# A change to a kernel

A Trainium2 kernel in Tile for eight cores. Each change is traced through the code before it is run; then its result is given, and at the end why.

## The inputs

From the reference program:

~~~python
D_MODEL = 1024
BATCH = 1
SEQ = 2048
DEPTH = 1
D_MIX = D_MODEL
D_MLSTM = D_MIX // 2
D_RWKV = D_MIX - D_MLSTM
MLSTM_HEADS = 4
MLSTM_HEAD_DIM = D_MLSTM // MLSTM_HEADS
MLSTM_CHUNK = 128
CONV_WIDTH = 4
RWKV_HEAD_DIM = 64
RWKV_HEADS = D_RWKV // RWKV_HEAD_DIM
DECAY_LORA = 64
ICLR_LORA = 64
GATE_LORA = 128
D_IN_MLSTM = 4 * D_MLSTM + 2 * MLSTM_HEADS
D_IN_RWKV = 3 * D_RWKV + DECAY_LORA + ICLR_LORA + GATE_LORA
D_IN = D_IN_MLSTM + D_IN_RWKV
D_FF = -(-8 * D_MODEL // (3 * 256)) * 256
MEM_TOKENS = 256
XATTN_HEADS = 4
XATTN_HEAD_DIM = D_MODEL // XATTN_HEADS
EPS = 1e-6
RWKV_LN_EPS = 64e-5
kernel_name = 'hybrid_mlstm_rwkv7_memxattn_block'
~~~

The reference program's inputs, by name, type and shape, before any split over the cores:

~~~text
x: bfloat16 [1, 2048, 1024]
mem: bfloat16 [1, 256, 1024]
norm_mix: bfloat16 [1, 1024]
w_in: bfloat16 [1, 1024, 3848]
mlstm_conv: bfloat16 [1, 4, 1024]
mlstm_i_bias: bfloat16 [1, 4]
mlstm_f_bias: bfloat16 [1, 4]
mlstm_norm: bfloat16 [1, 512]
rwkv_mu: bfloat16 [1, 1792]
rwkv_w0: bfloat16 [1, 512]
rwkv_w_up: bfloat16 [1, 64, 512]
rwkv_a0: bfloat16 [1, 512]
rwkv_a_up: bfloat16 [1, 64, 512]
rwkv_g_up: bfloat16 [1, 128, 512]
rwkv_k_k: bfloat16 [1, 512]
rwkv_k_a: bfloat16 [1, 512]
rwkv_r_k: bfloat16 [1, 8, 64]
rwkv_ln_w: bfloat16 [1, 512]
rwkv_ln_b: bfloat16 [1, 512]
w_mix_out: bfloat16 [1, 1024, 1024]
norm_xattn: bfloat16 [1, 1024]
norm_mem: bfloat16 [1, 1024]
xattn_wq: bfloat16 [1, 1024, 1024]
xattn_wkv: bfloat16 [1, 1024, 2048]
xattn_wo: bfloat16 [1, 1024, 1024]
norm_ffn: bfloat16 [1, 1024]
ffn_w_gate: bfloat16 [1, 1024, 2816]
ffn_w_up: bfloat16 [1, 1024, 2816]
ffn_w_down: bfloat16 [1, 2816, 1024]
norm_final: bfloat16 [1024]
~~~

## The kernel

This version passes the check below. Parts that the changes do not touch are left out, as marked.

~~~python
import math
import concourse.bass as bass
import concourse.tile as tile
from concourse import mybir
BF = mybir.dt.bfloat16
F32 = mybir.dt.float32
F32R = mybir.dt.float32r
H = mybir.dt.float16
ALU = mybir.AluOpType
AF = mybir.ActivationFunctionType
AX = mybir.AxisListType
PSUM = bass.MemoryType.PSUM
# ... lines 13 to 19 left out
KT = 8
# ... lines 21 to 37 left out
def bc(ap, shape):
    return ap.broadcast_to(shape)
class Arena:
    def __init__(self, pool, size):
        self.pool, self.size, self.used, self.n = pool, size, [], 0
    def __call__(self, shape, dtype, name, top=False):
        n = 1
        for d_ in shape[1:]:
# ... lines 46 to 59 left out
        t = self.pool.tile(shape, dtype, name=f"{name}_{self.n}", tag=f"{name}_{self.n}", offset=off)
# ... lines 61 to 64 left out
    def fits(self, shape, dtype):
        n = 1
        for d_ in shape[1:]:
# ... lines 68 to 80 left out
def kernel(tc, ins, outs):
    nc = tc.nc
    V, S, G, PE, SY = nc.vector, nc.scalar, nc.gpsimd, nc.tensor, nc.sync
# ... lines 84 to 96 left out
    with es:
        consts = es.enter_context(tc.tile_pool(name="consts", bufs=1))
        psn = {"a": 2, "b": 2, "c": 2, "m": 2}
        ps = es.enter_context(tc.tile_pool(name="ps", bufs=2, space=PSUM))
        work = es.enter_context(tc.tile_pool(name="work", bufs=2))
# ... lines 102 to 107 left out
        def evac(dst, src, pat="SV"):
            evn[pat] = evn.get(pat, -1) + 1
            if pat[evn[pat] % len(pat)] == "S":
                S.copy(dst, src)
            else:
                V.tensor_copy(dst, src)
        def weave(main, fill=()):
            main, fill = list(main), list(fill)
            n_turn = 0
            while main:
# ... lines 118 to 120 left out
                for lst in (main, fill):
# ... lines 122 to 132 left out
        identf = consts.tile([128, 128], F32, name="identf")
        G.memset(identf[:], 1.0)
        G.affine_select(identf[:], identf[:], pattern=[[-1, 128]], compare_op=ALU.is_equal, fill=0.0, base=0, channel_multiplier=1)
        ident = consts.tile([128, 128], H, name="ident")
        V.tensor_copy(ident[:], identf[:])
        identb = consts.tile([128, 128], BF, name="identb")
        V.tensor_copy(identb[:], identf[:])
        prow = consts.tile([32, 128], BF, name="prow")
# ... lines 141 to 146 left out
        WC = 192 + 256 + 512 + 8
        O_R, O_L, O_Q, O_V, O_G = 0, 192, 448, 704, 960
        wA0 = A([128, KT, WC], BF, "wA")
        wA = A([128, KT, WC], H, "wAf")
        uT = A([128, KT, 3 + T], BF, "uT")
        def load_w(o, start, n):
            SY.dma_start(out=wA0[:, :, o : o + n], in_=wcols(start, n))
        load_w(O_L, RB + 1536, 256)
        load_w(O_G, 2048, 8)
        epst = consts.tile([128, 1], F32, name="epst")
        V.memset(epst[:], EPS)
        dum = consts.tile([128, 1], F32, name="dum")
        S.activation(dum[:], epst[:], AF.Sqrt)
        xg = [A([128, 4, D], BF, "xt") for _ in range(4)]
        def load_x(i, eng):
            eng.dma_start(out=xg[i][:], in_=x[i * 512 : (i + 1) * 512, :].rearrange("(i p) d -> p i d", p=128))
        load_x(0, SY)
        for j in range(3):
# ... lines 165 to 170 stand in the diff
        P_CQ, P_CK = 10, 14
        V.memset(prw[:], 0.0)
        rowv = consts.tile([128, 128 + 64 + 64 + 2], BF, name="rows")
        rows = rowv
        G.dma_start(out=prw[P_MUL0 : P_MUL0 + 2, :], in_=mu[1536:1792].rearrange("(a p) -> a p", p=128))
        pidg = G.partition_id()
        headg = G.snap(pidg // 2)
        for h2 in range(2):
            G.dma_start(out=prw[0:3, 64 * h2 : 64 * h2 + 64], in_=mu[0:1536].rearrange("(j n) -> j n", n=512)[:, bass.ds(pidg * 64, 64)])
        for c_, nm in ((P_W0, "rwkv_w0"), (P_A0, "rwkv_a0"), (P_KK, "rwkv_k_k"), (P_KA, "rwkv_k_a")):
            G.dma_start(out=prw[c_ : c_ + 1, :].rearrange("a (h n) -> a h n", h=2), in_=ins[nm][0:1, :].unsqueeze(1).broadcast_to([1, 2, 64]))
        G.dma_start(out=prw[P_RK : P_RK + 1, :].rearrange("a (h n) -> a h n", h=2), in_=ins["rwkv_r_k"][0].unsqueeze(1).broadcast_to([1, 2, 64]))
        with tc.high_priority():
            pgm = pb("m", BF)
            PE.transpose(pgm[:, 0:8], prow[0:8, :], identb[0:8, 0:8])
            gmixf = consts.tile([128, KT], F32, name="gmixf")
            V.tensor_copy(gmixf[:], pgm[:, 0:8])
            for k in range(KT):
                V.tensor_scalar(wA[:, k, O_L:O_Q], wA0[:, k, O_L:O_Q], gmixf[:, k : k + 1], None, ALU.mult)
            V.tensor_tensor(wA[:, :, O_G : O_G + 8], wA0[:, :, O_G : O_G + 8], bc(gmixf[:].unsqueeze(2), [128, KT, 8]), ALU.mult)
            PF = 274
            pay = A([128, PF], F32, "pay")
            payh = pay[:].bitcast(H)
# ... lines 194 to 199 left out
            S.activation(ss2[:, 1, :], ss2[:, 0, :], AF.Sqrt, scale=1.0 / D, bias=epst[:])
            V.reciprocal(pay[:, 272:274], ss2[:, 1, :])
            for i in range(2):
# ... lines 203 to 207 left out
                evac(uo[:, :, i * 128 : (i + 1) * 128], pt[:].rearrange("p (k t) -> p k t", k=KT), "VS")
# ... lines 209 to 211 left out
                    PE.matmul(p[:, m * 256 : (m + 1) * 256], wA[:, k, O_L + m * 128 : O_L + (m + 1) * 128], uo[:, k, :], start=(k == 0), stop=(k == KT - 1))
            S.copy(payh[:, 0:512], p[:])
            p = pf("b")
            for i in range(2):
                for k in range(KT):
                    PE.matmul(p[:, 8 * i : 8 * i + 8], uo[:, k, i * 128 : (i + 1) * 128], wA[:, k, O_G : O_G + 8], start=(k == 0), stop=(k == KT - 1))
            V.tensor_copy(pay[:, 256:272], p[:, 0:16])
            payr = A([128, 8, PF], F32, "payr")
            with tc.collective(replica_groups=GROUPS, shared_outs=[payr[:]], sems=1) as cc:
                (recv,) = cc.sems
                inc = cc.remote_dma_broadcast_einops(payr[:], pay[:], remote_sem=recv, repeat="R p f -> S p R f")
                cc.wait_inc(recv, inc, acquire=[payr[:]])
        payrh = payr[:].rearrange("p r f -> p (r f)").bitcast(H).rearrange("p (r f) -> p r f", r=8)
        pida = S.partition_id()
# ... lines 226 to 239 stand in the diff
        S.dma_start(out=memt[:], in_=mem.rearrange("(i p) d -> p i d", p=128))
        conv = ins["mlstm_conv"][0]
        G.dma_start(out=prw[P_CQ : P_CQ + 4, :], in_=conv[:, bass.ds(headg * 128, 128)])
        G.dma_start(out=prw[P_CK : P_CK + 4, :], in_=conv[:, bass.ds(512 + headg * 128, 128)])
        lup = consts.tile([128, 64], BF, name="lup")
        G.tensor_copy(lup[0:1, 0:1], payh[0:1, 0:1])
        G.dma_start(out=lup[0:64, :], in_=ins["rwkv_w_up"][0])
        G.tensor_copy(lup[64:65, 0:1], payh[64:65, 0:1])
        G.dma_start(out=lup[64:128, :], in_=ins["rwkv_a_up"][0])
        gup = consts.tile([128, 64], BF, name="gup")
        G.tensor_copy(gup[0:1, 0:1], payh[0:1, 0:1])
        G.dma_start(out=gup[:], in_=ins["rwkv_g_up"][0])
        G.tensor_copy(rows[0:1, 0 : 1], payh[0:1, 0:1])
        G.dma_start(out=rows[:, 0:128], in_=ins["mlstm_norm"][0].partition_broadcast(128))
        G.tensor_copy(rows[0:1, 128 : 129], payh[0:1, 0:1])
        G.dma_start(out=rows[:, 128:192], in_=ins["rwkv_ln_w"][0].partition_broadcast(128))
        G.tensor_copy(rows[0:1, 192 : 193], payh[0:1, 0:1])
        G.dma_start(out=rows[:, 192:256], in_=ins["rwkv_ln_b"][0].partition_broadcast(128))
        G.tensor_copy(rows[0:1, 256 : 257], payh[0:1, 0:1])
        G.dma_start(out=rows[:, 256:257], in_=ins["mlstm_i_bias"][0].partition_broadcast(128))
        G.tensor_copy(rows[0:1, 257 : 258], payh[0:1, 0:1])
        G.dma_start(out=rows[:, 257:258], in_=ins["mlstm_f_bias"][0].partition_broadcast(128))
        G.tensor_copy(prw[32:56, 0:1], payh[32:56, 0:1])
# ... lines 263 to 309 stand in the diff
        V.tensor_copy(pr[:], pgm[:, 0:64])
        gxf = lambda j: pr[:, 32 + 8 * j : 40 + 8 * j]
        rk2 = consts.tile([128, 2], BF, name="rk2")
        V.memset(rk2[:], 0.0)
        V.tensor_copy(rk2[0:64, 0:1], pr[0:64, P_RK : P_RK + 1])
        V.tensor_copy(rk2[64:128, 1:2], pr[64:128, P_RK : P_RK + 1])
        om = consts.tile([128, 10], F32, name="om")
        V.tensor_scalar(om[:], pr[:, 0:10], -1.0, 1.0, ALU.mult, ALU.add)
        hp = consts.tile([128, 8], F32, name="hp")
        V.tensor_scalar(hp[:, 0:2], pr[:, P_W0 : P_W0 + 2], 0.5, None, ALU.mult)
        V.tensor_scalar(hp[:, 2:3], pr[:, P_KA : P_KA + 1], 0.5, None, ALU.mult)
        V.tensor_scalar(hp[:, 3:4], pr[:, P_KA : P_KA + 1], -0.5, 1.0, ALU.mult, ALU.add)
        mdiag = A([128, 2, 2, 128], H, "mdiag")
# ... lines 323 to 326 left out
        for k in range(KT):
            V.tensor_scalar(wA[:, k, 0:O_L], wA0[:, k, 0:O_L], gmixf[:, k : k + 1], None, ALU.mult)
# ... lines 329 to 332 left out
        def xpose(i):
# ... lines 334 to 336 left out
            evac(uT[:, :, 3 + i * 128 : 3 + (i + 1) * 128], pt[:].rearrange("p (k t) -> p k t", k=KT), "SV")
# ... lines 338 to 346 left out
        with tc.high_priority():
            rsg = consts.tile([128, 16], F32, name="rsg")
            V.tensor_copy(rsg[:].rearrange("p (r i) -> p r i", r=8), payr[:, :, 272:274])
            for pc in range(2):
                pR = pf("m")
                for hb in range(2):
                    b = 2 * pc + hb
                    for c in range(4):
                        PE.matmul(pR[64 * hb : 64 * hb + 64, c * 128 : (c + 1) * 128], bc(rsg[:, 4 * b + c : 4 * b + c + 1], [128, 64]), identf[:], start=True, stop=True)
                S.copy(R2[:, pc, :], pR[:])
# ... lines 357 to 362 left out
        A.free(wA0, *xg)
# ... lines 364 to 369 left out
        for k in range(KT):
            V.tensor_scalar(wA[:, k, O_Q:O_G], wA0[:, k, O_Q:O_G], gmixf[:, k : k + 1], None, ALU.mult)
# ... lines 372 to 384 left out
        for m, zz in ((0, zl0), (1, zl1)):
            for b in range(4):
                p = pf("a")
                s0 = 2 * b
                zv = payrh[:, :, m * 256 : (m + 1) * 256]
# ... lines 390 to 400 left out
            if m == 1:
                V.tensor_scalar(zz[:], zz[:], 0.5, 0.5, ALU.mult, ALU.add)
# ... lines 403 to 407 left out
        def rms_cols(src_sb, rsb, col_):
            sq_ = work.tile([128, D], H, name="nsq", bufs=1)
            S.activation(sq_[:], src_sb, AF.Square, accum_out=rsb[:, col_ : col_ + 1])
            V.tensor_scalar(rsb[:, col_ + 1 : col_ + 2], rsb[:, col_ : col_ + 1], 1.0 / D, EPS, ALU.mult, ALU.add)
            rsq(rsb[:, col_ + 2 : col_ + 3], rsb[:, col_ + 1 : col_ + 2])
            return rsb[:, col_ + 2 : col_ + 3]
        def norm_t(dst, src_sb, g_ap, rsb, col_, tag):
# ... lines 415 to 420 left out
            V.tensor_tensor(dst, pt_[:].rearrange("p (k t) -> p k t", k=KT), bc(g_ap.unsqueeze(2), [128, KT, 128]), ALU.mult)
        def mem_thread(pt_):
            kvs = A([128, 512], H, "kvs")
            mT = A([128, KT, 256], H, "mT")
            rsm = A([128, 8], F32, "rsmm")
            for i in range(2):
                norm_t(mT[:, :, i * 128 : (i + 1) * 128], memt[:, i], gxf(0), rsm, 3 * i, pt_)
                yield
            p = pf(pt_)
            for k in range(KT):
                PE.matmul(p[:, 0:256], wkv[:, k, 0:128], mT[:, k, :], start=(k == 0), stop=(k == KT - 1))
            S.copy(kvs[:, 0:256], p[:, 0:256])
            yield
            p = pf(pt_)
            for m in range(2):
                for k in range(KT):
                    PE.matmul(p[:, m * 128 : (m + 1) * 128], mT[:, k, m * 128 : (m + 1) * 128], wkv[:, k, 128:256], start=(k == 0), stop=(k == KT - 1))
            S.copy(kvs[:, 256:512], p[:, 0:256])
            with tc.collective(replica_groups=GROUPS, shared_outs=[kvr[:]], sems=1) as cc:
                (recv,) = cc.sems
                inc = cc.remote_dma_broadcast_einops(kvr[:], kvs[:], remote_sem=recv, repeat="R p f -> S p R f")
                cc.wait_inc(recv, inc, acquire=[kvr[:]])
            A.free(wkv, mT, memt, kvs, rsm)
            yield
        def ml_proj():
# ... lines 446 to 449 left out
            v1 = A([128, 8, 129], H, "v1")
            so = A([128, 8, 128], H, "so")
            qk = A([128, 2, 1024], H, "qk")
            sh["v1"], sh["so"], sh["qk"] = v1, so, qk
            rsh5 = A([128, 8], F32, "rsh5")
            V.tensor_scalar(rsh5[:], rsh[:], 0.5, None, ALU.mult)
            V.memset(v1[:, :, 128:129], 1.0)
# ... lines 457 to 467 left out
            for c in range(8):
# ... lines 469 to 471 left out
                S.activation(v1[:, c, 0:128], p[:, 0:128], AF.Copy, scale=rsh[:, c : c + 1])
                S.activation(so[:, c, :], p[:, 128:256], AF.Tanh, scale=rsh5[:, c : c + 1])
                yield
            A.free(uT, wA, R2, Rh, rsh, rsh5)
            for m in range(2):
                for b in range(2):
# ... lines 478 to 482 left out
                    V.scalar_tensor_tensor(qk[:, m, b * 512 : (b + 1) * 512], th[:], 1.0, p[:], ALU.add, ALU.mult)
                    yield
            A.free(zq, cdiag)
        def ml_gates():
            gw = A([128, 12, 16], F32, "gw")
            bf2 = A([128, 2], F32, "bf2")
            V.tensor_copy(bf2[:], rows[:, 256:258])
            for g_ in range(2):
                gsrc = payr[:, :, 256:272].rearrange("p r (i g) -> p r i g", i=2)[:, :, :, bass.ds(4 * g_ + headv, 1)].rearrange("p r i g -> p r (i g)")
                V.tensor_scalar(gw[:, g_, :].rearrange("p (r i) -> p r i", r=8), gsrc, bf2[:, g_ : g_ + 1], None, ALU.add)
            V.scalar_tensor_tensor(gw[:, 2, :], gw[:, 1, :], -1.0, gw[:, 1, :], ALU.mult, ALU.max)
            S.activation(gw[:, 3, :], gw[:, 2, :], AF.Exp, scale=-1.0)
            S.activation(gw[:, 2, :], gw[:, 3, :], AF.Ln, bias=1.0)
            V.scalar_tensor_tensor(gw[:, 3, :], gw[:, 1, :], 0.0, gw[:, 2, :], ALU.min, ALU.subtract)
            pq = pf("m")
            PE.matmul(pq[:, 0:16], triu[:], gw[:, 3, :], start=True, stop=True)
            PE.matmul(pq[:, 16:32], onesf[:], gw[:, 3, :], start=True, stop=True)
# ... lines 500 to 503 left out
            V.tensor_tensor_scan(tot[:, 1:17], onesf[:, 0:16], tots[:], 0.0, ALU.mult, ALU.add)
            V.tensor_tensor(gw[:, 4, :], pq[:, 0:16], tot[:, 0:16], ALU.add)
            V.tensor_tensor(gw[:, 5, :], gw[:, 0, :], gw[:, 4, :], ALU.subtract)
# ... lines 507 to 512 left out
            V.tensor_tensor_scan(pm[:], onesf[0:16, :], eT[:], -3.0e38, ALU.mult, ALU.max)
# ... lines 514 to 517 left out
            PE.matmul(px[:, 0:16], onesf[0:16, :], dg[:], start=True, stop=True)
# ... lines 519 to 522 left out
            V.tensor_tensor_scan(mx[:, 1:17], onesf[:, 0:16], cmx[:], 0.0, ALU.mult, ALU.max)
            yield
            py = pf("m")
            PE.matmul(py[0:16, 0:1], mx[0:1, 0:16], onesf[0:1, 0:1], start=True, stop=True)
# ... lines 527 to 534 left out
            V.tensor_tensor(gw[:, 6, :], mx[:, 0:16], gw[:, 10, :], ALU.subtract)
            V.scalar_tensor_tensor(gw[:, 7, :], gw[:, 4, :], -1.0, gw[:, 10, :], ALU.mult, ALU.subtract)
            V.tensor_tensor(gw[:, 8, :], gw[:, 5, :], mx[:, 1:17], ALU.subtract)
            V.tensor_tensor(gw[:, 9, :], mx[:, 0:16], mx[:, 1:17], ALU.subtract)
# ... lines 539 to 541 left out
            SY.dma_start(out=md[:].flatten().rearrange("(c t) -> c t", c=16), in_=mt[:])
            mb = A([128, 8, 128], F32, "mb")
            SY.dma_start(out=mb[:].rearrange("p c t -> p (c t)"), in_=md[bass.ds(half, 1), :].rearrange("a t -> (a t)").partition_broadcast(128))
            gh = A([128, 12, 8], F32, "gh")
            SY.dma_start(out=gh[:], in_=gw[:, :, bass.ds(half * 8, 8)])
            sh["gh"], sh["mb"] = gh, mb
            A.free(payr, pay, gw, bf2, tot, tots, eT, pm, dg, mx, cmx, mpv, mt)
            yield
        def ml_core():
            gh, mb, v1, so, qk = (sh[n_] for n_ in ("gh", "mb", "v1", "so", "qk"))
            ktm = A([128, 8, 128], H, "ktm")
            pk = pb("m")
            for c in range(8):
                PE.transpose(pk[:, c * 128 : (c + 1) * 128], qk[:, 1, c * 128 : (c + 1) * 128], ident[:])
# ... lines 556 to 562 stand in the diff
                p = pf("m")
                PE.matmul(p[:, 0:129], ktm[:, c, :], vw[:, c, :], start=True, stop=True)
                V.scalar_tensor_tensor(cloc[:, c + 1, :], cloc[:, c, :], gh[:, 9, c : c + 1], p[:, 0:129], ALU.mult, ALU.add)
                yield
            call = A([128, 9, 130], F32, "call")
            V.memset(call[:, 0, :], 0.0)
            csend = A([128, 130], F32, "csend")
            V.memset(csend[:, 129:130], 0.0)
            V.tensor_copy(csend[:, 0:129], cloc[:, 8, :])
            with tc.collective(replica_groups=GROUPS, shared_outs=[call[:, 1:9, :]], sems=1) as cc:
# ... lines 573 to 578 stand in the diff
            G.dma_start(out=c0[:].unsqueeze(1), in_=call[:, bass.ds(slot, 1), :])
            fc = A([128, 8], F32, "fc")
            V.tensor_scalar(fc[:], gh[:, 11, :], gh[:, 11, 0:1], None, ALU.subtract)
            S.activation(fc[:], fc[:], AF.Exp, scale=-1.0)
            cb = A([128, 8, 129], H, "cb")
            SC = 128 ** -0.5
            sint = A([128, 8], F32, "sint")
            V.tensor_scalar(sint[:], gh[:, 6, :], SC, None, ALU.mult)
            hm = A([128, 8, 129], F32, "hm")
            for c in range(8):
                V.scalar_tensor_tensor(cb[:, c, :], c0[:, 0:129], fc[:, c : c + 1], cloc[:, c, :], ALU.mult, ALU.add)
            yield
            for c in range(8):
                p = pf("m")
                PE.matmul(p[:, 0:128], qk[:, 1, c * 128 : (c + 1) * 128], qk[:, 0, c * 128 : (c + 1) * 128], start=True, stop=True)
                ex = work.tile([128, 128], F32, name="ex", bufs=2)
                V.scalar_tensor_tensor(ex[:], mb[:, c, :], gh[:, 5, c : c + 1], maskbig[:], ALU.subtract, ALU.max)
# ... lines 596 to 599 left out
                PE.matmul(p2[:, 0:129], pT[:], v1[:, c, :], start=True, stop=True)
                PE.matmul(p2[:, 256:385], qk[:, 0, c * 128 : (c + 1) * 128], cb[:, c, :], start=True, stop=True)
                S.activation(hm[:, c, :], p2[:, 256:385], AF.Copy, scale=sint[:, c : c + 1])
                V.tensor_tensor(hm[:, c, :], hm[:, c, :], p2[:, 0:129], ALU.add)
                yield
            st = A([128, 6, 8], F32, "mst")
            V.scalar_tensor_tensor(st[:, 0, :], hm[:, :, 128], -1.0, hm[:, :, 128], ALU.mult, ALU.max)
            V.tensor_tensor(st[:, 0, :], st[:, 0, :], gh[:, 7, :], ALU.max)
            V.reciprocal(st[:, 1, :], st[:, 0, :])
            hsq = A([128, 8, 128], F32, "hsq")
            V.tensor_tensor(hsq[:], hm[:, :, 0:128], hm[:, :, 0:128], ALU.mult)
            V.tensor_reduce(st[:, 2, :], hsq[:], AX.X, ALU.add)
            V.tensor_tensor(st[:, 3, :], st[:, 1, :], st[:, 1, :], ALU.mult)
            V.tensor_tensor(st[:, 3, :], st[:, 3, :], st[:, 2, :], ALU.mult)
            V.tensor_scalar(st[:, 3, :], st[:, 3, :], 1.0 / 128, EPS, ALU.mult, ALU.add)
            rsq(st[:, 3, :], st[:, 3, :])
            V.tensor_tensor(st[:, 4, :], st[:, 3, :], st[:, 1, :], ALU.mult)
# ... lines 617 to 623 stand in the diff
            with tc.collective(replica_groups=GROUPS, shared_outs=[ymr[:]], sems=1) as cc:
                (s0,) = cc.sems
                i0 = cc.remote_dma_broadcast_einops(ymr[:], ym[:], remote_sem=s0, rearrange="R p S f -> S p R f")
                cc.wait_inc(s0, i0, acquire=[ymr[:]])
            yield
        sh = {}
        def chain(*gens):
            for g_ in gens:
                yield from g_
        C1 = -0.5 * math.exp(-0.5)
        AR = [A([128, 4, 2, 128], F32R, "AR") for _ in range(2)]
        Bf = [A([128, 4, 128], F32R, "Bf") for _ in range(2)]
        Kf = [A([128, 4, 128], F32R, "Kf") for _ in range(2)]
        A0 = [A([128, 4, 128], H, "A0") for _ in range(2)]
# ... lines 638 to 646 left out
        def mixes(pc):
            for j in (1, 0, 2):
                a = work.tile([128, 512], H, name="rmix")
                V.tensor_scalar(a[:], zr[:, j, pc, 1:513], om[:, P_MUR + j : P_MUR + j + 1], None, ALU.mult)
                V.scalar_tensor_tensor(rkv[:, j, pc], zr[:, j, pc, 0:512], pr[:, P_MUR + j : P_MUR + j + 1], a[:], ALU.mult, ALU.add)
        def kknorm(pc):
# ... lines 653 to 656 left out
            PE.matmul(pn[:], bm64c[:], k2[:], start=True, stop=True)
# ... lines 658 to 662 left out
        def elem(pc):
# ... lines 664 to 675 left out
            S.activation(lwf, pw[:], AF.Tanh, scale=0.5, bias=hp[:, 0:1])
            V.tensor_scalar(lwf, lwf, C1, C1, ALU.mult, ALU.add)
            yield
            aa = work.tile([128, 512], F32, name="aa", bufs=1)
            S.activation(aa[:], pa[:], AF.Tanh, scale=0.5, bias=hp[:, 1:2])
            cum = work.tile([128, 4, 128], F32, name="cum", tag="f1")
            cumf = cum[:].rearrange("p c t -> p (c t)")
            V.tensor_tensor_scan(cumf, rst[:].rearrange("p c t -> p (c t)"), lwf, 0.0, ALU.mult, ALU.add)
# ... lines 684 to 687 left out
            V.tensor_tensor(dcy[:, pc, :, 3:4], cum[:, :, 127:128], cum[:, :, 63:64], ALU.subtract)
            S.activation(dcy[:, pc, :, 2:4], dcy[:, pc, :, 2:4], AF.Exp)
            V.tensor_tensor(cum[:], cum[:], bc(dcy[:, pc, :, 0:1], [128, 4, 128]), ALU.subtract)
            V.tensor_tensor(lw[:], cum[:], lw[:], ALU.subtract)
# ... lines 692 to 695 left out
            c4 = lambda t_: t_.rearrange("p (c t) -> p c t", c=4)
            d0 = bc(dcy[:, pc, :, 2:3], [128, 4, 128])
            d1 = bc(dcy[:, pc, :, 3:4], [128, 4, 128])
# ... lines 699 to 712 left out
            V.tensor_scalar(kpf[:], aa[:], hp[:, 2:3], hp[:, 3:4], ALU.mult, ALU.add)
# ... lines 714 to 719 left out
            V.tensor_scalar(aa[:], aa[:], 0.5, 0.5, ALU.mult, ALU.add)
# ... lines 721 to 728 left out
        tm, tmask, WU, QT, MT, Gd = ([None] * 4 for _ in range(6))
        def block(b, tag):
# ... lines 731 to 734 left out
            RH = A([128, 4, 64], H, "RH")
            done.add(f"s{b}")
            P0 = 64 * hb
            tm[b] = A([128, 4, 4, 64], H, "tm")
            tmask[b] = A([128, 4, 4, 128], H, "tmask")
            WU[b] = A([128, 4, 128], H, "WU")
            QT[b] = A([64, 4, 128], H, "QT")
            MT[b] = A([64, 4, 64], H, "MT")
            Gd[b] = A([64, 4, 64], F32, "Gd")
            sl = slice(P0, P0 + 64)
            idh = ident[sl, sl]
            p = pb(tag)
            for c in range(4):
                srcs = (A0[pc][sl, c, :], Bh[pc][sl, c, :], Kh[pc][sl, c, :], rkv[sl, 2, pc, c * 128 : (c + 1) * 128])
# ... lines 749 to 755 stand in the diff
                p = pf(tag)
# ... lines 757 to 763 stand in the diff
            V.tensor_tensor(NL[:], pl[:].rearrange("p (c t) -> p c t", c=4), bc(lows[:].unsqueeze(1), [128, 4, 128]), ALU.mult)
            for l in range(3):
                (V if l == 0 else G).tensor_tensor(NM[:, l], NL[:], bc(masks4[:, l, :].unsqueeze(1), [128, 4, 128]), ALU.mult)
            V.tensor_tensor(DX[:, 0], tmask[b][:, 0:4, 0, :], bc(bm16T[:].unsqueeze(1), [128, 4, 128]), ALU.mult)
            V.tensor_tensor(DX[:, 1], DX[:, 0], bc(ident[:].unsqueeze(1), [128, 4, 128]), ALU.add)
            Dk = NM[:, 0]
            DTk = DX[:, 0]
            XT = DX[:, 1]
            yield
            for step in range(3):
                last = step == 2
                pd = pf(tag)
                for c in range(4):
                    PE.matmul(pd[:, c * 128 : (c + 1) * 128], DTk[:, c, :], Dk[:, c, :], start=True, stop=True)
                if not last:
                    pdt = pf(tag)
                    for c in range(4):
# ... lines 781 to 790 stand in the diff
                px_ = pf(tag)
                for c in range(4):
# ... lines 793 to 806 stand in the diff
                yield
                pp = pf(tag)
# ... lines 809 to 815 stand in the diff
                    PE.matmul(px_[:, c * 128 : (c + 1) * 128], X[:, c, :], Pm[:, c, :], start=True, stop=False)
                    PE.matmul(px_[:, c * 128 : (c + 1) * 128], ident[:], XT[:, c, :], start=False, stop=True)
                yield
                if not last:
                    pxx = pf(tag)
                    for c in range(4):
# ... lines 822 to 858 stand in the diff
            for c in range(4):
                ch = 4 * b + c
                PE.matmul(pm_[0:64, c * 128 : c * 128 + 64], WU[b][:, c, 0:64], tm[b][:, c, 1, :], start=True, stop=True)
                PE.matmul(pm_[0:64, c * 128 + 64 : c * 128 + 128], tm[b][:, c, 1, :], WU[b][:, c, 64:128], start=True, stop=False)
                PE.matmul(pm_[0:64, c * 128 + 64 : c * 128 + 128], tm[b][:, c, 2, :], tm[b][:, c, 3, :], start=False, stop=True)
                PE.matmul(pq_[0:64, c * 128 : (c + 1) * 128], WU[b][:, c, 0:64], tmask[b][:, c, 1, :], start=True, stop=False)
                PE.matmul(pq_[0:64, c * 128 : (c + 1) * 128], idh, R0[pc][sl, c, :], start=False, stop=True)
            pmv = pm_[0:64, :].rearrange("p (c x j) -> p c x j", c=4, x=2)
            S.copy(MT[b][:, 0:4, :], pmv[:, :, 0, :])
            V.tensor_copy(Gd[b][:, 0:4, :], pmv[:, :, 1, :])
            S.copy(QT[b][:, 0:4, :], pq_[0:64, :].rearrange("p (c t) -> p c t", c=4))
            A.free(*pnt, NM, DX, RH)
            yield
# ... lines 872 to 877 left out
        def states(lo, hi, tag):
            for c in range(lo, hi):
# ... lines 880 to 885 left out
                V.scalar_tensor_tensor(SG[:, c % 2, :], Sf[:, c, :], dsc[:, c : c + 1], Gd[c // 4][:, c % 4, :], ALU.mult, ALU.add)
                V.tensor_tensor(Sb[:, c + 1, :], p[0:64, 0:64], SG[:, c % 2, :], ALU.add)
                V.tensor_tensor(Sf[:, c + 1, :], p[0:64, 0:64], SG[:, c % 2, :], ALU.add)
                yield
        def outy(pc, tag, lo, hi):
# ... lines 891 to 897 left out
            for q_ in range(2):
                V.tensor_tensor(bon[:, 4 * q_ : 4 * q_ + 4], tm[2 * pc + q_][:, :, 3, :], bc(sts[:, 4, 4 * q_ : 4 * q_ + 4].unsqueeze(2), [128, 4, 64]), ALU.mult)
            G.tensor_tensor(bon[:], bon[:], bc(rows[:, 192:256].unsqueeze(1), [128, 8, 64]), ALU.add)
# ... lines 901 to 904 left out
            for c8 in range(8):
                c = 8 * pc + c8
                o = slice(c8 * 64, c8 * 64 + 64)
                PE.matmul(py_[:, o], tmask[c // 4][:, c % 4, 1, :], WU[c // 4][:, c % 4, 64:128], start=True, stop=False)
                PE.matmul(py_[:, o], tmask[c // 4][:, c % 4, 3, :], tm[c // 4][:, c % 4, 3, :], start=False, stop=False)
# ... lines 910 to 916 left out
            V.tensor_reduce(sts[:, 0, :], yv, AX.X, ALU.add)
            V.tensor_scalar(sts[:, 1, :], sts[:, 0, :], 1.0 / 64, None, ALU.mult)
            yc = work.tile([128, 8, 64], F32, name="yc", bufs=1, tag="yc")
            V.tensor_tensor(yc[:], yv, bc(sts[:, 1, :].unsqueeze(2), [128, 8, 64]), ALU.subtract)
            S.activation(y2[:], yc[:], AF.Square)
            yield
            V.tensor_reduce(sts[:, 2, :], y2[:], AX.X, ALU.add)
            V.tensor_scalar(sts[:, 3, :], sts[:, 2, :], 1.0 / 64, 64e-5, ALU.mult, ALU.add)
            rsq(sts[:, 3, :], sts[:, 3, :])
            V.tensor_tensor(yc[:], yc[:], bc(rows[:, 128:192].unsqueeze(1), [128, 8, 64]), ALU.mult)
            yield
            V.tensor_tensor(yc[:], yc[:], bc(sts[:, 3, :].unsqueeze(2), [128, 8, 64]), ALU.mult)
            V.tensor_tensor(yc[:], yc[:], bon[:], ALU.add)
# ... lines 930 to 948 left out
        def loader():
            def get(shape, dt, nm):
                while not A.fits(shape, dt) or A.room() < reserve[0]:
                    yield
                sbd["_"] = A(shape, dt, nm, top=True)
            yield from until(lambda: {"ml", "s2", "s3"} <= done)
# ... lines 955 to 958 left out
            for nm, src in (("wmix", "w_mix_out"), ("wq", "xattn_wq"), ("wo", "xattn_wo")):
                sbd[nm] = []
                for k4 in range(4):
                    yield from get([128, 2, D], BF, nm)
                    w_ = sbd["_"]
                    SY.dma_start(out=w_[:], in_=ins[src][0].rearrange("(k p) n -> p k n", p=128)[:, 2 * k4 : 2 * k4 + 2, :])
# ... lines 965 to 983 left out
        def stage_b(i, tag):
# ... lines 985 to 987 left out
            wmix, xo, h, uC, rsm = (sbd[n_] for n_ in ("wmix", "xo", "h", "uC", "rsm"))
# ... lines 989 to 996 left out
            for n in range(2):
# ... lines 998 to 1000 left out
                V.tensor_tensor(h[:, i, n * 512 : (n + 1) * 512], p[:], xo[:, i, n * 512 : (n + 1) * 512], ALU.add)
# ... lines 1002 to 1009 left out
            for g_ in range(2):
# ... lines 1011 to 1014 left out
                evac(qT[:, 4 * g_ : 4 * g_ + 4, :].rearrange("p m t -> p (m t)"), p[:])
# ... lines 1016 to 1018 left out
            for g_ in range(2):
# ... lines 1020 to 1029 left out
                for hh in range(2):
                    hd = 2 * g_ + hh
                    S.activation(ee[:, hh], p[:, hh * 256 : (hh + 1) * 256], AF.Exp, scale=1.0 / 16, bias=ssum[:, 1, hd : hd + 1], accum_out=ssum[:, 2, hd : hd + 1])
                V.reciprocal(ssum[:, 3, hs_], ssum[:, 2, hs_])
                pp = work.tile([128, 2, 256], H, name="pp", tag="kp")
                for hh in range(2):
                    hd = 2 * g_ + hh
                    V.tensor_scalar(pp[:, hh], ee[:, hh], ssum[:, 3, hd : hd + 1], None, ALU.mult)
                yield
                pt = pb(tag)
                for q_ in range(4):
                    PE.transpose(pt[:, q_ * 128 : (q_ + 1) * 128], pp[:].rearrange("p a m -> p (a m)")[:, q_ * 128 : (q_ + 1) * 128], ident[:])
                evac(pTs[:, hs_].rearrange("p a m t -> p (a m t)"), pt[:, 0:512])
# ... lines 1043 to 1046 left out
            for g_ in range(2):
# ... lines 1048 to 1052 left out
                evac(oT[:, 4 * g_ : 4 * g_ + 4, :].rearrange("p m t -> p (m t)"), p[:])
                yield
            for n in range(2):
# ... lines 1056 to 1058 left out
                V.tensor_tensor(h[:, i, n * 512 : (n + 1) * 512], h[:, i, n * 512 : (n + 1) * 512], p[:], ALU.add)
                yield
            norm_t(uC[:, :, i * 128 : (i + 1) * 128], h[:, i, :], gxf(2), rsm, 6 + 3 * i, tag)
            A.free(yT, uB, qT, pTs, ssum, oT)
            yield
        def mark(nm, *ts):
            done.add(nm)
            A.free(*ts)
            yield
        def outs_c():
            yield from until(lambda: {"b0", "b1"} <= done)
            A.free(AR[0], Bf[0], Kf[0], A0[0], R0[0], Bh[0], Kh[0])
            yield from outy(0, "c", 0, 8)
            A.free(tm[0], tm[1], tmask[0], tmask[1], WU[0], WU[1], QT[0], QT[1])
            yield from stage_b(0, "c")
        def outs_1():
# ... lines 1075 to 1081 stand in the diff
        A.free(AR[1], Bf[1], Kf[1], A0[1], R0[1], Bh[1], Kh[1], rkv)
        weave(fill, ld)
        weave([(outs_1(), 1)], cthread + ld)
        weave([(stage_b(1, "a"), 1)] + cthread, ld)
        h, uC, rsm = sbd["h"], sbd["uC"], sbd["rsm"]
        A.free(*sbd["wmix"], *sbd["wq"], *sbd["wo"], sbd["xo"], ymr, yrr, yr, ym, kvr)
        gfin = A([128, D], BF, "gfin")
        G.dma_start(out=gfin[:], in_=ins["norm_final"][:].partition_broadcast(128))
        hT = A([128, FK, 256], H, "hT")
        weave([], ld)
        tags = "abcm"
        def step_ld(n):
            for _ in range(n):
                if ld:
                    next(ld[0][0], None)
        for f in range(NF):
            step_ld(40)
            wg, wu = ffg[2 * f], ffg[2 * f + 1]
            for m in range(FB // 128):
# ... lines 1101 to 1108 left out
                V.scalar_tensor_tensor(t2[:], th[:], 1.0, p[:, 0:256], ALU.add, ALU.mult)
# ... lines 1110 to 1114 left out
        for i in range(2):
            for n in range(2):
# ... lines 1117 to 1119 left out
                V.tensor_tensor(h[:, i, n * 512 : (n + 1) * 512], h[:, i, n * 512 : (n + 1) * 512], p[:], ALU.add)
# ... lines 1121 to 1123 left out
            V.tensor_scalar(rsm[:, cc_ + 1 : cc_ + 2], rsm[:, cc_ : cc_ + 1], 1.0 / D, EPS, ALU.mult, ALU.add)
            rsq(rsm[:, cc_ + 2 : cc_ + 3], rsm[:, cc_ + 1 : cc_ + 2])
# ... lines 1126 to 1134 left out
~~~

## The check

Each version is built for the chip and then run in the instruction-level simulator with its race detector on. The run must end, and the outputs must be finite and agree with the reference within bounds. A version can fail by a data race, a semaphore race, a deadlock, NaN or inf, wrong values, a read of memory that it has not written, or a refusal by the build. The simulator fills memory that was never written with NaN and refuses most reads of bytes that still belong to an earlier tile. Tile gives a tile its slot at its first write; tiles of one tag take their slots in the order in which the code first writes them, while other ready work may be reordered; a deadlock over slots is found when the kernel is built.

## Change 1, to the kernel above

~~~diff
--- before.py
+++ after.py
@@ -165,6 +165,47 @@
             load_w(O_R + 64 * j, RB + 512 * j + pid * 64, 64)
         load_x(1, SY)
         load_x(2, SY)
+        onesf = consts.tile([128, 128], F32, name="onesf")
+        V.memset(onesf[:], 1.0)
+        maskT = consts.tile([128, 2, 128], H, name="maskT")
+        G.memset(maskT[:], 1.0)
+        G.affine_select(maskT[:, 0, :], maskT[:, 0, :], pattern=[[1, 128]], compare_op=ALU.is_gt, fill=0.0, base=0, channel_multiplier=-1)
+        G.affine_select(maskT[:, 1, :], maskT[:, 1, :], pattern=[[1, 128]], compare_op=ALU.is_ge, fill=0.0, base=0, channel_multiplier=-1)
+        mhalf = consts.tile([128, 16], F32, name="mhalf")
+        V.memset(mhalf[:], -0.5)
+        def rsq(dst, src):
+            G.tensor_tensor(dst, src, mhalf[:, 0 : src.shape[-1]], ALU.pow)
+        triu = consts.tile([128, 128], F32, name="triu")
+        V.tensor_copy(triu[:], maskT[:, 1, :])
+        maskbig = consts.tile([128, 128], F32, name="maskbig")
+        V.tensor_scalar(maskbig[:], triu[:], -1.0, -30000.0, ALU.add, ALU.mult)
+        lows = consts.tile([128, 128], H, name="lows")
+        G.memset(lows[:], 1.0)
+        G.affine_select(lows[:], lows[:], pattern=[[-1, 128]], compare_op=ALU.is_gt, fill=0.0, base=0, channel_multiplier=1)
+        def blockmask(n, name):
+            m = consts.tile([128, 128 // n, n], H, name=name)
+            G.memset(m[:], 1.0)
+            G.affine_select(m[:], m[:], pattern=[[-n, 128 // n], [0, n]], compare_op=ALU.is_ge, fill=0.0, base=0, channel_multiplier=1)
+            G.affine_select(m[:], m[:], pattern=[[n, 128 // n], [0, n]], compare_op=ALU.is_ge, fill=0.0, base=n - 1, channel_multiplier=-1)
+            return m[:].rearrange("p a b -> p (a b)")
+        bm16 = blockmask(16, "bm16")
+        bm32 = blockmask(32, "bm32")
+        bm64 = blockmask(64, "bm64")
+        bm16T = consts.tile([128, 128], H, name="bm16T")
+        V.tensor_tensor(bm16T[:], bm16, maskT[:, 0, :], ALU.mult)
+        masks4 = consts.tile([128, 4, 128], H, name="masks4")
+        V.tensor_tensor(masks4[:, 0, :], bm16, lows[:], ALU.mult)
+        V.tensor_tensor(masks4[:, 1, :], bm32, bm16, ALU.subtract)
+        V.tensor_tensor(masks4[:, 1, :], masks4[:, 1, :], lows[:], ALU.mult)
+        V.tensor_tensor(masks4[:, 2, :], bm64, bm32, ALU.subtract)
+        V.tensor_tensor(masks4[:, 2, :], masks4[:, 2, :], lows[:], ALU.mult)
+        V.tensor_scalar(masks4[:, 3, :], bm64, -1.0, 1.0, ALU.mult, ALU.add)
+        V.tensor_tensor(masks4[:, 3, :], masks4[:, 3, :], lows[:], ALU.mult)
+        rst = consts.tile([128, 4, 128], F32, name="rst")
+        V.memset(rst[:], 1.0)
+        V.memset(rst[:, :, 0:1], 0.0)
+        bm64c = consts.tile([128, 128], H, name="bm64c")
+        V.tensor_copy(bm64c[:], bm64)
         prw = consts.tile([64, 128], BF, name="prw")
         mu = ins["rwkv_mu"][0]
         P_MUR, P_MUK, P_MUV, P_W0, P_A0, P_KK, P_KA, P_RK, P_MUL0, P_MUL1 = range(10)
@@ -226,14 +267,14 @@
         heada = S.snap(pida // 2)
         G.tensor_copy(xg[3][0:1, 0, 0:1], payh[0:1, 0:1])
         for o in (O_Q, O_Q + 128, O_V, O_V + 128):
-            V.tensor_copy(wA0[0:1, 0, o : o + 1], payrh[0:1, 0, 0:1])
+            G.tensor_copy(wA0[0:1, 0, o : o + 1], payh[0:1, 0:1])
         load_x(3, SY)
         for o, st_ in ((O_Q, 0), (O_Q + 128, 512), (O_V, 1024), (O_V + 128, 1536)):
             S.dma_start(out=wA0[:, :, o : o + 128], in_=wcols(heada * 128 + st_, 128))
         wkv = A([128, KT, 256], BF, "wkv")
         memt = A([128, 2, D], BF, "memt")
         for t_ in (wkv[0:1, 0, 0:1], wkv[0:1, 0, 128:129], memt[0:1, 0, 0:1]):
-            V.tensor_copy(t_, payr[0:1, 0, 0:1].bitcast(H)[:, 0:1])
+            G.tensor_copy(t_, payh[0:1, 0:1])
         wkvd = ins["xattn_wkv"][0]
         S.dma_start(out=wkv[:, :, 0:128], in_=wkvd[:, bass.ds(pida * 128, 128)].rearrange("(k p) n -> p k n", p=128))
         S.dma_start(out=wkv[:, :, 128:256], in_=wkvd[:, bass.ds(1024 + pida * 128, 128)].rearrange("(k p) n -> p k n", p=128))
@@ -263,47 +304,6 @@
         for j, nm in enumerate(("norm_mem", "norm_xattn", "norm_ffn")):
             G.dma_start(out=prw[32 + 8 * j : 40 + 8 * j, :], in_=ins[nm][0].rearrange("(k p) -> k p", p=128))
         A.free(xp, uo, ss2)
-        onesf = consts.tile([128, 128], F32, name="onesf")
-        V.memset(onesf[:], 1.0)
-        maskT = consts.tile([128, 2, 128], H, name="maskT")
-        G.memset(maskT[:], 1.0)
-        G.affine_select(maskT[:, 0, :], maskT[:, 0, :], pattern=[[1, 128]], compare_op=ALU.is_gt, fill=0.0, base=0, channel_multiplier=-1)
-        G.affine_select(maskT[:, 1, :], maskT[:, 1, :], pattern=[[1, 128]], compare_op=ALU.is_ge, fill=0.0, base=0, channel_multiplier=-1)
-        mhalf = consts.tile([128, 16], F32, name="mhalf")
-        V.memset(mhalf[:], -0.5)
-        def rsq(dst, src):
-            G.tensor_tensor(dst, src, mhalf[:, 0 : src.shape[-1]], ALU.pow)
-        triu = consts.tile([128, 128], F32, name="triu")
-        V.tensor_copy(triu[:], maskT[:, 1, :])
-        maskbig = consts.tile([128, 128], F32, name="maskbig")
-        V.tensor_scalar(maskbig[:], triu[:], -1.0, -30000.0, ALU.add, ALU.mult)
-        lows = consts.tile([128, 128], H, name="lows")
-        G.memset(lows[:], 1.0)
-        G.affine_select(lows[:], lows[:], pattern=[[-1, 128]], compare_op=ALU.is_gt, fill=0.0, base=0, channel_multiplier=1)
-        def blockmask(n, name):
-            m = consts.tile([128, 128 // n, n], H, name=name)
-            G.memset(m[:], 1.0)
-            G.affine_select(m[:], m[:], pattern=[[-n, 128 // n], [0, n]], compare_op=ALU.is_ge, fill=0.0, base=0, channel_multiplier=1)
-            G.affine_select(m[:], m[:], pattern=[[n, 128 // n], [0, n]], compare_op=ALU.is_ge, fill=0.0, base=n - 1, channel_multiplier=-1)
-            return m[:].rearrange("p a b -> p (a b)")
-        bm16 = blockmask(16, "bm16")
-        bm32 = blockmask(32, "bm32")
-        bm64 = blockmask(64, "bm64")
-        bm16T = consts.tile([128, 128], H, name="bm16T")
-        V.tensor_tensor(bm16T[:], bm16, maskT[:, 0, :], ALU.mult)
-        masks4 = consts.tile([128, 4, 128], H, name="masks4")
-        V.tensor_tensor(masks4[:, 0, :], bm16, lows[:], ALU.mult)
-        V.tensor_tensor(masks4[:, 1, :], bm32, bm16, ALU.subtract)
-        V.tensor_tensor(masks4[:, 1, :], masks4[:, 1, :], lows[:], ALU.mult)
-        V.tensor_tensor(masks4[:, 2, :], bm64, bm32, ALU.subtract)
-        V.tensor_tensor(masks4[:, 2, :], masks4[:, 2, :], lows[:], ALU.mult)
-        V.tensor_scalar(masks4[:, 3, :], bm64, -1.0, 1.0, ALU.mult, ALU.add)
-        V.tensor_tensor(masks4[:, 3, :], masks4[:, 3, :], lows[:], ALU.mult)
-        rst = consts.tile([128, 4, 128], F32, name="rst")
-        V.memset(rst[:], 1.0)
-        V.memset(rst[:, :, 0:1], 0.0)
-        bm64c = consts.tile([128, 128], H, name="bm64c")
-        V.tensor_copy(bm64c[:], bm64)
         pgm = pb("m", BF)
         PE.transpose(pgm[:, 0:64], prw[:], identb[0:64, 0:64])
         pr = consts.tile([128, 64], F32, name="pr")
@@ -556,7 +556,7 @@
             S.copy(ktm[:].rearrange("p c t -> p (c t)"), pk[:])
             yield
             vw = A([128, 8, 129], H, "vw")
-            V.tensor_tensor(vw[:], v1[:], bc(gh[:, 8, :].unsqueeze(2), [128, 8, 129]), ALU.mult)
+            G.tensor_tensor(vw[:], v1[:], bc(gh[:, 8, :].unsqueeze(2), [128, 8, 129]), ALU.mult)
             cloc = A([128, 9, 129], F32, "cloc")
             V.memset(cloc[:, 0, :], 0.0)
             for c in range(8):
@@ -573,6 +573,10 @@
                 (recv,) = cc.sems
                 inc = cc.remote_dma_broadcast_einops(call[:, 1:9, :], csend[:], remote_sem=recv, repeat="R p f -> S p R f")
                 cc.wait_inc(recv, inc, acquire=[call[:, 1:9, :]])
+            sh.update(ktm=ktm, vw=vw, cloc=cloc, call=call, csend=csend)
+            yield
+        def ml_out():
+            gh, mb, v1, so, qk, ktm, vw, cloc, call, csend = (sh[n_] for n_ in ("gh", "mb", "v1", "so", "qk", "ktm", "vw", "cloc", "call", "csend"))
             yield
             c0 = A([128, 130], F32, "c0")
             slot = G.snap((pidg % 2) * pidg)
@@ -617,7 +621,8 @@
             V.tensor_scalar(st[:, 4, :], st[:, 4, :], 0.5, None, ALU.mult)
             yield
             gte = A([128, 8, 128], H, "gte")
-            V.scalar_tensor_tensor(gte[:], so[:], 1.0, bc(rows[:, 0:128].unsqueeze(1), [128, 8, 128]), ALU.add, ALU.mult)
+            S.activation(gte[:], so[:], AF.Copy, bias=1.0)
+            G.tensor_tensor(gte[:], gte[:], bc(rows[:, 0:128].unsqueeze(1), [128, 8, 128]), ALU.mult)
             V.tensor_tensor(hsq[:], hm[:, :, 0:128], bc(st[:, 4, :].unsqueeze(2), [128, 8, 128]), ALU.mult)
             V.tensor_tensor(ym[:], hsq[:], gte[:], ALU.mult)
             A.free(mb, gh, ktm, vw, cloc, call, csend, c0, fc, cb, sint, hm, st, hsq, gte, qk, v1, so)
@@ -749,7 +754,7 @@
                 for q_, s_ in enumerate(srcs):
                     o = (c * 4 + q_) * 64
                     PE.transpose(p[:, o : o + 64], s_, idh)
-            evac(tm[b][:, 0:4].rearrange("p c q j -> p (c q j)"), p[:])
+            evac(tm[b][:, 0:4].rearrange("p c q j -> p (c q j)"), p[:], "SVS")
             yield
             pl = pf(tag)
             for c in range(4):
@@ -757,7 +762,13 @@
                 ar = AR[pc][sl, c].rearrange("p a t -> p (a t)")
                 PE.matmul(p[:, 0:256], Bf[pc][sl, c, :], ar, start=True, stop=True)
                 PE.matmul(p[:, 256:512], Kf[pc][sl, c, :], ar, start=True, stop=True)
-                V.tensor_tensor(tmask[b][:, c].rearrange("p (x y) t -> p x y t", x=2), p[:].rearrange("p (x y t) -> p x y t", x=2, y=2), bc(maskT[:].unsqueeze(1), [128, 2, 2, 128]), ALU.mult)
+                tv = tmask[b][:, c].rearrange("p (x y) t -> p x y t", x=2)
+                mv = bc(maskT[:].unsqueeze(1), [128, 2, 2, 128])
+                if c % 2 == 0:
+                    V.tensor_tensor(tv, p[:].rearrange("p (x y t) -> p x y t", x=2, y=2), mv, ALU.mult)
+                else:
+                    S.copy(tmask[b][:, c].rearrange("p q t -> p (q t)"), p[:])
+                    G.tensor_tensor(tv, tv, mv, ALU.mult)
                 PE.matmul(pl[:, c * 128 : (c + 1) * 128], AR[pc][sl, c, 0, :], Bf[pc][sl, c, :], start=True, stop=True)
                 yield
             NL = pnt[6]
@@ -781,10 +792,10 @@
                         PE.matmul(pdt[:, c * 128 : (c + 1) * 128], Dk[:, c, :], DTk[:, c, :], start=True, stop=True)
                 yield
                 D2 = pnt[(0, 3, 0)[step]]
-                evac(D2[:].rearrange("p c t -> p (c t)"), pd[:])
+                evac(D2[:].rearrange("p c t -> p (c t)"), pd[:], "SVS")
                 if not last:
                     D2T = pnt[(1, 4)[step]]
-                    evac(D2T[:].rearrange("p c t -> p (c t)"), pdt[:])
+                    evac(D2T[:].rearrange("p c t -> p (c t)"), pdt[:], "SVS")
                     DTk = D2T[:]
                 Dk = D2[:]
                 yield
@@ -793,14 +804,14 @@
                     PE.matmul(px_[:, c * 128 : (c + 1) * 128], Dk[:, c, :], XT[:, c, :], start=True, stop=False)
                     PE.matmul(px_[:, c * 128 : (c + 1) * 128], ident[:], XT[:, c, :], start=False, stop=True)
                 X2 = pnt[(2, 5, 2)[step]]
-                evac(X2[:].rearrange("p c t -> p (c t)"), px_[:])
+                evac(X2[:].rearrange("p c t -> p (c t)"), px_[:], "SVS")
                 XT = X2[:]
             yield
             px_ = pb(tag)
             for c in range(4):
                 PE.transpose(px_[:, c * 128 : (c + 1) * 128], XT[:, c, :], ident[:])
             Xn = pnt[1]
-            evac(Xn[:].rearrange("p c t -> p (c t)"), px_[:, 0:512])
+            evac(Xn[:].rearrange("p c t -> p (c t)"), px_[:, 0:512], "SVS")
             X = Xn[:]
             for lv in range(1, 3):
                 last = lv == 2
@@ -809,7 +820,7 @@
                 for c in range(4):
                     PE.matmul(pp[:, c * 128 : (c + 1) * 128], NM[:, lv, c, :], XT[:, c, :], start=True, stop=True)
                 Pm = pnt[(3, 0, 3)[lv - 1]]
-                evac(Pm[:].rearrange("p c t -> p (c t)"), pp[:])
+                evac(Pm[:].rearrange("p c t -> p (c t)"), pp[:], "SVS")
                 yield
                 px_ = pf(tag)
                 for c in range(4):
@@ -822,37 +833,37 @@
                         PE.matmul(pxx[:, c * 128 : (c + 1) * 128], Pm[:, c, :], X[:, c, :], start=True, stop=False)
                         PE.matmul(pxx[:, c * 128 : (c + 1) * 128], ident[:], X[:, c, :], start=False, stop=True)
                     X2 = pnt[(4, 1)[lv - 1]]
-                    evac(X2[:].rearrange("p c t -> p (c t)"), pxx[:])
+                    evac(X2[:].rearrange("p c t -> p (c t)"), pxx[:], "SVS")
                     X = X2[:]
                 XT2 = pnt[(5, 2, 5)[lv - 1]]
-                evac(XT2[:].rearrange("p c t -> p (c t)"), px_[:])
+                evac(XT2[:].rearrange("p c t -> p (c t)"), px_[:], "SVS")
                 XT = XT2[:]
             yield
             pv = pf(tag)
             for c in range(4):
                 PE.matmul(pv[:, c * 64 : c * 64 + 64], tmask[b][:, c, 2, :], tm[b][:, c, 3, :], start=True, stop=True)
-            evac(RH[:].rearrange("p c t -> p (c t)"), pv[:, 0:256])
+            evac(RH[:].rearrange("p c t -> p (c t)"), pv[:, 0:256], "SVS")
             yield
             pu = pf(tag)
             for c in range(4):
                 PE.matmul(pu[:, c * 128 : c * 128 + 64], XT[:, c, :], tm[b][:, c, 0, :], start=True, stop=True)
                 PE.matmul(pu[:, c * 128 + 64 : c * 128 + 128], XT[:, c, :], RH[:, c, :], start=True, stop=True)
             Y = pnt[3]
-            evac(Y[0:64].rearrange("p c t -> p (c t)"), pu[0:64, :])
-            evac(Y[64:128].rearrange("p c t -> p (c t)"), pu[64:128, :])
+            evac(Y[0:64].rearrange("p c t -> p (c t)"), pu[0:64, :], "SVS")
+            evac(Y[64:128].rearrange("p c t -> p (c t)"), pu[64:128, :], "SVS")
             yield
             pz_ = pf(tag)
             for c in range(4):
                 PE.matmul(pz_[64:128, c * 128 : (c + 1) * 128], tmask[b][0:64, c, 0, 64:128], Y[0:64, c, :], start=True, stop=True)
             Z = pnt[0]
-            evac(Z[64:128].rearrange("p c t -> p (c t)"), pz_[64:128, :])
+            evac(Z[64:128].rearrange("p c t -> p (c t)"), pz_[64:128, :], "SVS")
             G.tensor_copy(WU[b][0:64], Y[0:64])
             yield
             pu = pf(tag)
             for c in range(4):
                 PE.matmul(pu[64:128, c * 128 : (c + 1) * 128], XT[64:128, c, 64:128], Z[64:128, c, :], start=True, stop=False)
                 PE.matmul(pu[64:128, c * 128 : (c + 1) * 128], ident[64:128, 64:128], Y[64:128, c, :], start=False, stop=True)
-            evac(WU[b][64:128].rearrange("p c t -> p (c t)"), pu[64:128, :])
+            evac(WU[b][64:128].rearrange("p c t -> p (c t)"), pu[64:128, :], "SVS")
             yield
             pm_ = pf(tag)
             pq_ = pf(tag)
@@ -1075,7 +1086,9 @@
             yield from outy(1, "a", 8, 15)
             A.free(zl1, prd, dsc, *tm[2:], *tmask[2:], *WU[2:], *QT[2:], *MT, *Gd, Sb, Sf, SG)
         weave([(elem(0), 1), (ml_proj(), 2)])
-        fill = [(chain(ml_gates(), mem_thread("m"), ml_core(), mark("ml")), 1, -250)]
+        fill0 = [(chain(ml_gates(), ml_core()), 1, 150)]
+        fill1 = [(chain(mem_thread("m"), ml_out(), mark("ml")), 1, -150)]
+        fill = [(chain(fill0[0][0], fill1[0][0]), 1)]
         ld = [(loader(), 2, -1500)]
         cthread = [(chain(elem(1), mark("e1", zr, zl0, kks, dcy, dall), outs_c()), 1)]
         weave([(chain(block(0, "a"), mark("b0"), block(2, "a")), 2), (chain(block(1, "b"), mark("b1"), block(3, "b")), 2)], cthread + fill + ld)
~~~

### Trace

1. Hunks in order.
 - Mask and constant block (`onesf` to `bm64c`, with `rsq`) moved up, before `prw`; same `consts` tags.
 - Four `wA0` gate copies: V reading `payrh` becomes G reading `payh`. The same for `wkv` and `memt`.
 - Old mask block removed.
 - `vw` product moves from V to G.
 - `ml_core` is cut after its collective; `sh.update(...)` and a new `ml_out` follow.
 - `gte`: one V instruction becomes `S.activation(... AF.Copy, bias=1.0)` plus a G product.
 - Many `evac` calls get pattern `"SVS"`.
 - `tmask` for odd `c`: S copies PSUM to fp16, then G masks in place.
 - `fill` becomes one chain: gates, `ml_core`, `mem_thread`, `ml_out`, mark.

2. Moved constants. Does any line in the block need a name defined later? It uses `consts`, `H`, `F32`, `ALU`, `G`, `V` and `nc` engines only. `bm16T` reads `maskT[:, 0, :]`, and `masks4` reads `bm16`, `bm32`, `bm64` and `lows`, each written above it. The printed uses of `rsq` come later, and `mhalf` is filled by a memset next to the definition. The pool has bufs=1 with separate names, so the total is unchanged. Closed.

3. Gate copies. `payh` is `pay[:].bitcast(H)`, and element 0 is written by `S.copy(payh[:, 0:512], p[:])` before. Operand shapes are `[1,1]` on both sides, in SBUF, which GpSimd may read and write. The cast fp16 to BF also appears in `G.tensor_copy(lup[0:1, 0:1], payh[0:1, 0:1])`. Who overwrites the dummy values? For `wA0` four DMAs cover `O_Q`, `O_Q + 128`, `O_V` and `O_V + 128`, each 128 wide; for `wkv` two DMAs of 128 columns; for `memt` one whole DMA. Tile tracks the write-after-write. Does losing the read of `payr` remove a needed wait? `rsg` and `zv` read `payr` themselves, after `cc.wait_inc(recv, inc, acquire=[payr[:]])`. The copies only delayed loads.

4. `vw` on G: inputs `v1` [128,8,129] and a broadcast of `gh[:, 8, :]`, both in SBUF, with no PSUM operand. Both are written before: `v1` by S and a V memset in `ml_proj`, `gh` by the SY DMA. Tile orders the `PE.matmul(... vw[:, c, :])` after it. Closed.

5. The split. `ml_out` unpacks ten names: `gh, mb` come from `ml_gates`, `v1, so, qk` from `ml_proj`, and the last five from `sh.update(ktm=ktm, vw=vw, cloc=cloc, call=call, csend=csend)`. Since `chain` runs `yield from` in order, `ml_out`'s body begins only after `ml_core` has returned. The `A.free(mb, gh, ktm, ...)` list uses only names local to `ml_out` or unpacked there, plus outer ones. `call` is received under its own collective with `sems=1`; `kvr` then under another. Every core traces the same order, with each send ahead of the wait that counts it, so no cycle of waits shows between the collectives.

6. Space. `wkv` and `memt` (4 KiB each) now live through `ml_core`, while `ktm`, `vw`, `cloc`, `call` and `csend` live through `mem_thread`. Arena capacity and most neighbours are left out, so no total can be formed.

7. `fill` bookkeeping. `fill0` and `fill1` hold generators that only the final chain consumes. Two-element tuples are also given in `cthread`, so a missing third entry has precedent. `mark("ml")` still comes last, and `loader` waits on `{"ml", "s2", "s3"}`; `weave(fill, ld)` drains `fill` as main. No cycle shows.

8. `gte`. ScalarE computes func(scale * in + bias), per the Trainium skill's ScalarE page, so Copy with bias 1.0 gives `so + 1`, between 0 and 2. The G product with `rows` in BF is in SBUF. The in-place write is elementwise. Fine.

9. `"SVS"`: `evn.get(pat, -1) + 1` starts at 0, and `pat[evn[pat] % 3]` gives S, V, S. Both engines may read PSUM. `Y[0:64]` and `Y[64:128]` may go to different engines on one bank, on which Tile serializes the pair.

10. Odd-`c` mask. For c = 0: V reads fp32 `p`, multiplies by `maskT`, then rounds to fp16. For c = 1: `S.copy(tmask[b][:, c].rearrange("p q t -> p (q t)"), p[:])`, then `G.tensor_tensor(tv, tv, mv, ALU.mult)`. Shapes: 512 columns and 4 x 128; legal, and Tile orders S, G and later PE. c = 2 as c = 0, c = 3 as c = 1.

11. Does rounding before masking keep the values finite? `p[:, 0:256]` is Bf.T @ AR, row s, column t. `maskT` keeps t > s (or t >= s) and zeroes the rest. The decay line `V.tensor_scalar(lwf, lwf, C1, C1, ...)` gives a log decay of C1 * (1 + tanh), from 0 down to -0.607, and `cum` is its running sum over 128 tokens. `AR` and `Bf` are F32R; their forming lines are left out, but `cum` is recentred by `dcy`, the usual split into exp(cum_t) and exp(-cum_s). A kept entry then holds exp(cum_t - cum_s) <= 1. A masked entry such as t = 0, s = 127 holds exp of the opposite sign: with tanh near 0, 127 * 0.303 = 38.5, about 5e16; at the extreme about e^77, still finite in fp32.

12. fp16 ends at 65504, about e^11. In the old path 5e16 * 0 = 0 before rounding. In the new path S rounds 5e16 to fp16, which overflows to inf, and G then computes inf * 0 = NaN. The Trainium skill does not say that the fp16 output saturates. A mean log decay above roughly 0.09 per token, before the vector magnitudes, is enough. The drawn `rwkv_w0` is not printed, so a weak decay could stay below the limit.

13. Reach: `DX[:, 0]` multiplies `tmask[b][:, 0:4, 0, :]` by `bm16T`, and NaN survives a zero mask. `WU`, `py_` and `yr` follow, so it would spread to the outputs. `pl` is masked from PSUM by `lows` in fp32 and stays clean.

14. Weighing. Nothing in ordering, names or collectives fails. The fp16 copy of unmasked products is the fault, conditional on decay strength; the F32R operands and the recentring suggest a range that fp16 does not hold. The forecast is NaN from the odd chunks, with an unprinted weak decay the main way to pass.

Verdict before the run: it produces NaN or inf (chance of passing: 38 in 100).

### Result

The version produced NaN or inf.

~~~text
concourse.bass_interp.WorkerFailure: Worker process crashed during simulation: 5 (exit code 1), 6 (exit code 1), 7 (exit code 1), 8 (exit code 1)
Worker 5 raised bass_rust.NonfiniteError: tmask_83_1058 has 170 nonfinite elements, 0.2593994140625%
(The other workers' errors are in this exception's `raised`, and on stderr.)
~~~

## Trying a fix

Step 12 found it. Worker 5 names `tmask_83_1058`; 170 nonfinite elements at 0.2594% means 65536, one chunk's 128 x 512. The other workers' errors are not printed. The repair must mask in fp32; `DX`, unwritten until after the loop, likely holds exactly 512 such words.

~~~diff
--- before.py
+++ after.py
@@ -768,6 +768,7 @@
                     V.tensor_tensor(tv, p[:].rearrange("p (x y t) -> p x y t", x=2, y=2), mv, ALU.mult)
                 else:
-                    S.copy(tmask[b][:, c].rearrange("p q t -> p (q t)"), p[:])
-                    G.tensor_tensor(tv, tv, mv, ALU.mult)
+                    raw = DX[:, 0:2].rearrange("p a c t -> p (a c t)").bitcast(F32)
+                    S.copy(raw, p[:])
+                    G.tensor_tensor(tv, raw.rearrange("p (x y t) -> p x y t", x=2, y=2), mv, ALU.mult)
                 PE.matmul(pl[:, c * 128 : (c + 1) * 128], AR[pc][sl, c, 0, :], Bf[pc][sl, c, :], start=True, stop=True)
                 yield
~~~

The masked products stay fp32 until GpSimd multiplies them by zero, so only kept values are rounded to fp16, as in the passing version. No space is added, and Tile orders chunk 3's copy and the later `DX` writes after the masking reads. The risks are the left-out layout of `DX`, the widening bitcast, and a fault in the reordered collectives that the stop hid; the failing version did at least build. Chance of passing: 77 in 100.

The patched version passed the check.

The patch cures the fault: the offload to ScalarE and GpSimd stays, and the mask multiplies fp32 values before the fp16 write. The pass, not repeated on a chip, bears out the guess that `DX` fits the view. Given up is an overlap: with one scratch area, chunk 3's `S.copy` must wait for chunk 1's `G.tensor_tensor`. No other printed line rounds these products before masking. The try's "must mask in fp32" is too strong: what is needed is that the entries which the mask discards stay finite until they are multiplied, and fp32 is one type that holds them. The message does not say whether `S` or `G` raised it.

## Why change 1 failed

The rule is to mask before narrowing wherever the discarded entries can exceed the narrow type's range; it comes from arithmetic and the code. Before the change `V.tensor_tensor` read the fp32 PSUM values of each chunk, multiplied them by `maskT` and only then rounded, which even `c` kept.

On a chip the harm follows from the same arithmetic, if the fp16 copy overflows to inf there: inf times a zero mask is NaN, and `tmask` feeds the matmuls.

The trace in hindsight. The cause is the one forecast. Step 12 decided it, with step 10's order of rounding and masking; both hold.

Step 11 rested on left-out lines for `AR` and `Bf`, and step 12 left the unprinted `rwkv_w0` open. The runs speak to that doubt: the failure shows nonfinite fp16 elements, and the patched version, which changes only where the unmasked products are held, passes. So with the drawn inputs masked products do leave fp16's range. The nonfinite elements are few among the 32768 masked ones of a chunk, which fits entries far from the diagonal. Step 6's space doubt is settled too: the build went through.

To carry over. When a change splits a masked PSUM evacuation into a narrow copy and a later mask, bound the entries that the mask discards against the narrow dtype, since a zero multiply cannot remove an inf.
